# A change to a kernel

A Trainium2 kernel in Tile. Each change is traced through the code before it is run; then its result is given, and at the end why.

## The inputs

From the reference program:

~~~python
D_MODEL = 1024
BATCH = 1
SEQ = 512
DEPTH = 1
DEC_BATCH = 8
DEC_SEQ = 4
PAST_LEN = 4096
PAGE_SIZE = 128
HG_HEADS = 4
HG_DK = 128
HG_DV = 128
HG_CHUNK = 64
MLA_HEADS = 4
QK_NOPE = 128
QK_ROPE = 64
V_DIM = 128
Q_LORA = 768
KV_LORA = 256
ROPE_THETA = 10000.0
Q_BLOCK = 128
D_FF = 2816
EPS = 1e-6
HG_KW = HG_HEADS * HG_DK
HG_WIDTH = HG_HEADS * HG_DV
MLA_WIDTH = MLA_HEADS * V_DIM
MIX_WIDTH = HG_WIDTH + MLA_WIDTH
IN_SIZES = (HG_KW, HG_KW, HG_WIDTH, HG_WIDTH, Q_LORA, KV_LORA, QK_ROPE)
IN_WIDTH = sum(IN_SIZES)
IN_OFFSETS = [int(v) for v in np.cumsum(IN_SIZES)[:-1]]
N_NORMS = 6
kernel_name = "hymba_hgrn2_mla_macaron_step"
_drawn_inputs = setup_inputs
def setup_inputs(seed: int = 0) -> dict:
    key = jax.random.key(seed)
    ks = jax.random.split(key, 20)
    n_pages = PAST_LEN // PAGE_SIZE
    n_used = DEC_BATCH * n_pages
    n_pool = (5 * n_used) // 4
    nrm = lambda k, shape, s: jax.random.normal(k, shape, dtype=jnp.float32) * s
    page_table = jax.random.permutation(ks[5], n_pool)[:n_used].reshape(DEC_BATCH, n_pages).astype(jnp.int32)
    return {
        "x_prompt": nrm(ks[0], (BATCH, SEQ, D_MODEL), 1.0),
        "x_sample": nrm(ks[1], (DEC_BATCH, DEC_SEQ, D_MODEL), 1.0),
        "cache_kv_latent": nrm(ks[2], (DEPTH, n_pool, PAGE_SIZE, KV_LORA), 1.0),
        "cache_k_rope": nrm(ks[3], (DEPTH, n_pool, PAGE_SIZE, QK_ROPE), 1.0),
        "state_hgrn": nrm(ks[4], (DEPTH, DEC_BATCH, HG_HEADS, HG_DK, HG_DV), 0.5),
        "page_table": page_table,
        "hgrn_lb_logits": nrm(ks[6], (DEPTH + 1, HG_KW), 0.5),
        "norm_g": 1.0 + nrm(ks[7], (DEPTH, N_NORMS, D_MODEL), 0.1),
        "w_ffn_gate": nrm(ks[8], (DEPTH, 2, D_MODEL, D_FF), D_MODEL ** -0.5),
        "w_ffn_up": nrm(ks[9], (DEPTH, 2, D_MODEL, D_FF), D_MODEL ** -0.5),
        "w_ffn_down": nrm(ks[10], (DEPTH, 2, D_FF, D_MODEL), D_FF ** -0.5),
        "w_in": nrm(ks[11], (DEPTH, D_MODEL, IN_WIDTH), D_MODEL ** -0.5),
        "q_norm_g": 1.0 + nrm(ks[12], (DEPTH, Q_LORA), 0.1),
        "w_q_up": nrm(ks[13], (DEPTH, Q_LORA, MLA_HEADS, QK_NOPE + QK_ROPE), Q_LORA ** -0.5),
        "kv_norm_g": 1.0 + nrm(ks[14], (DEPTH, KV_LORA), 0.1),
        "w_kv_up": nrm(ks[15], (DEPTH, KV_LORA, MLA_HEADS, QK_NOPE + V_DIM), KV_LORA ** -0.5),
        "hg_norm_g": 1.0 + nrm(ks[16], (DEPTH, HG_DV), 0.1),
        "w_out": nrm(ks[17], (DEPTH, MIX_WIDTH, D_MODEL), MIX_WIDTH ** -0.5),
    }
def setup_inputs(seed=0):
    import zlib
    import numpy as np
    out = dict(_drawn_inputs(seed))
    spreads = {}
    factors = {'cache_k_rope': 3.51, 'q_norm_g': 3.498}
    for name, (base, spread) in spreads.items():
        noise = np.random.default_rng([zlib.crc32(name.encode()), seed]).standard_normal(out[name].shape)
        drawn = base * np.exp(spread * noise) if base else spread * noise
        out[name] = __import__('jax').numpy.asarray(drawn.astype(out[name].dtype))
    for name, factor in factors.items():
        out[name] = (out[name] * factor).astype(out[name].dtype)
    return out
~~~

## The kernel

This version passes the check below. Parts that the changes do not touch are left out, as marked.

~~~python
import numpy as np
from contextlib import ExitStack, contextmanager
import concourse.bass as bass
import concourse.tile as tile
from concourse import mybir
from concourse._compat import with_exitstack
F32 = mybir.dt.float32
F32R = mybir.dt.float32r
BF16 = mybir.dt.bfloat16
I32 = mybir.dt.int32
U8 = mybir.dt.uint8
AF = mybir.ActivationFunctionType
ALU = mybir.AluOpType
AX = mybir.AxisListType
P = 128
D = 1024
KD = D // P
TP = 512
NB = 8
NT = 4
TS = NB * NT
T = TP + TS
HS = (256, T - 256)
HM = max(HS)
DFF = 2816
NF = DFF // P
FCH = (((0, 8), (8, 7), (15, 7)), ((0, 6), (6, 6), (12, 5), (17, 5)))
NH = 4
R = 256
RD = 64
QL = 768
KQ = QL // P
PAST = 4096
PAGE = 128
NPG = PAST // PAGE
ROWS = 8
NBLK = PAST * NB // (P * ROWS)
EPS = 1e-6
SCALE = 1.0 / float(np.sqrt(192.0))
NEG = -1e30
STAG = 4
PJ, PJU = ((0, 0, 0, 0), (2, 2, 2, 9)), 0
NPS, PRT = {"ps": 4, "acc": 4, "pr": 1}, "ps"
USQ, PPOOL = (), 2
JOBS = (0, 1, 2, 6, 7, 8, 3, 4, 5)
CQ, NST = (0, 0, 0, 0, 3), 3
FILL = (3, (6,), 8)
PTB, PEB, QNB = 2, 2, 1
QB, DRATE = 1, 0.8
KHB, STB = 2, 1
NAT_D, NAT_N = 8, 8
POOL_D, POOL_M, POOL_N, POOL_E, POOL_F = 4, 4, 4, 0, 4
LEVELS = (64, 32, 16, 8, 4, 2, 1)
C_ID, C_COS, C_SIN, C_RST, C_CAUS, C_NEW, C_VB, C_P8 = np.cumsum([0, 128, T, T, T, 128, TS, NB]).tolist()
C_W = C_P8 + 1
V_QG, V_KVG, V_HGG, V_LB = 48, 54, 56, 57
V_N = 65
def _constants():
    cf = np.zeros((P, C_W), np.float32)
    p = np.arange(P)
    cf[:, C_ID : C_ID + P] = np.eye(P, dtype=np.float32)
    pos = np.concatenate([np.arange(TP), PAST + np.tile(np.arange(NT), NB)]).astype(np.float32)
    half = RD // 2
# ... lines 64 to 67 left out
    t = np.arange(T)
    cf[:, C_RST : C_RST + T] = np.where(t < TP, t % P != 0, t % NT != 0)[None, :]
    cf[:, C_CAUS : C_CAUS + P] = np.where(p[None, :] <= p[:, None], 0.0, NEG)
    qb, qt = p // (NT * NH), (p // NH) % NT
    s = np.arange(TS)
    ok = (s[None, :] // NT == qb[:, None]) & (s[None, :] % NT <= qt[:, None])
    cf[:, C_NEW : C_NEW + TS] = np.where(ok, 0.0, NEG)
    cf[:, C_VB : C_VB + NB] = p[:, None] // NT == np.arange(NB)[None, :]
    cf[:, C_P8] = p % 16
    cm = np.zeros((P, len(LEVELS) + 1, P), np.float32)
    for i, m in enumerate(LEVELS):
        blk = p // (2 * m)
        up = (p // m) % 2
        cm[:, i] = (blk[:, None] == blk[None, :]) & (up[:, None] == 0) & (up[None, :] == 1)
    cm[:, len(LEVELS)] = np.eye(P, dtype=np.float32)
    return cf, cm
@with_exitstack
# ... lines 85 to 89 left out
):
    nc = tc.nc
    sb = ctx.enter_context(tc.tile_pool(name="sb", bufs=1))
    act = ctx.enter_context(tc.tile_pool(name="act", bufs=1))
    pp = ctx.enter_context(tc.tile_pool(name="pp", bufs=1, space=bass.MemoryType.PSUM))
    dr = ctx.enter_context(tc.tile_pool(name="dr", bufs=1, space=bass.MemoryType.DRAM))
    cur = [sb]
    nc.scalar.preload_act_table_set("natural_log_exp_and_others")
    halves = (slice(0, HS[0]), slice(HS[0], T))
    BOTH = (0, 1)
    def mk(shape, dt, tag, bufs=1, pool=None):
        return (pool or cur[-1]).tile(shape, dt, name=tag, tag=tag, bufs=bufs)
    @contextmanager
    def scope(name):
        with tc.tile_pool(name=name, bufs=1, reuse_waits="tile") as p_:
            cur.append(p_)
            yield p_
            cur.pop()
    def ps(name, tag="ps"):
        return pp.tile([P, 512], F32, name=name, tag=tag, bufs=NPS[tag])
    def f32(ap):
        return ap.bitcast(F32)
    def actslot(name, x, dt=F32, shape=None):
        return mk(shape or [P, KD, HS[x]], dt, name + "ab"[x], pool=act)
    ident = mk([P, P], F32, "ident")
    nc.scalar.dma_start(ident, cf[:, C_ID : C_ID + P])
    h = [actslot("h", x) for x in BOTH]
    def hslices(lo, n):
        out = []
        for x in BOTH:
            o = halves[x].start
            a, b = max(lo, o), min(lo + n, halves[x].stop)
            if a < b:
                out.append((x, slice(a - o, b - o), slice(a - lo, b - lo)))
        return out
# ... lines 125 to 184 left out
    def gcol(j):
        return gv[:, j : j + 1]
    def split(hi, lo, src):
        nc.scalar.copy(hi, src)
        nc.vector.tensor_tensor(lo, src, f32(hi), op=ALU.subtract)
    def tmp(tag, n, bufs=2, pool=sb):
        return mk([P, HM], F32, tag, bufs, pool=pool)[:, :n]
    def sumsq_pe(srcs):
        n = srcs[0].shape[-1]
        pr = ps("pr", PRT)
        for k, s in enumerate(srcs):
            q = tmp("sq1", n)
            nc.scalar.activation(q, s, AF.Square)
            nc.tensor.matmul(pr[:, :n], ones, q, start=k == 0, stop=k == len(srcs) - 1)
        return pr[:, :n]
    def sumsq(srcs, eng=None):
        n = srcs[0].shape[-1]
        acc = tmp("ssq", n)
        for k, s in enumerate(srcs):
            if k == 0:
                nc.scalar.activation(acc, s, AF.Square)
            else:
                q = tmp("sq1", n)
                nc.scalar.activation(q, s, AF.Square)
                (eng or nc.vector).tensor_tensor(acc, acc, q, op=ALU.add)
        return allsum(acc)
    def allsum(acc):
        pr = ps("pr", PRT)
        n = acc.shape[-1]
        nc.tensor.matmul(pr[:, :n], ones, acc, start=True, stop=True)
        return pr[:, :n]
    def rstd(out, ss, n, r=None):
        t = tmp("rs_t", out.shape[-1])
        if r is None:
            nc.scalar.activation(t, ss, AF.Ln, scale=1.0 / n, bias=epst)
            nc.scalar.activation(out, t, AF.Exp, scale=-0.5)
        else:
            nc.vector.tensor_tensor(t, r, r, op=ALU.mult)
            nc.vector.scalar_tensor_tensor(t, ss, 1.0 / n, t, op0=ALU.mult, op1=ALU.mult)
            nc.scalar.activation(t, t, AF.Ln, scale=1.0, bias=epst)
            nc.scalar.activation(t, t, AF.Exp, scale=-0.5)
            nc.vector.tensor_tensor(out, t, r, op=ALU.mult)
    def scaled_split(hi, lo, src, g):
        nc.scalar.mul(hi, src, g)
        nc.vector.scalar_tensor_tensor(lo, src, g, f32(hi), op0=ALU.mult, op1=ALU.subtract)
    def make_u(norm, x):
        h_ = actslot("uh", x, F32R)
        l_ = actslot("ul", x, F32R)
        r = tmp("rn" + "ab"[x], HS[x], 1)
        for k in range(KD):
            scaled_split(h_[:, k], l_[:, k], h[x][:, k], gcol(norm * 8 + k))
        rstd(r, (sumsq_pe if norm in USQ else sumsq)([h[x][:, k] for k in range(KD)]), D)
        return h_, l_, r
    wcnt = [0, 0]
    def weight(srcs, kt, bufs=0):
        w = mk([P, 8, P], F32, "wraw", 3, pool=sb)
        if bufs:
            wh = mk([P, 8, P], F32R, "whx", STAG, pool=st)
            wl = mk([P, 8, P], F32R, "wlx", STAG, pool=st)
        else:
            wh = mk([P, 8, P], F32R, "wh", 2, pool=sb)
            wl = mk([P, 8, P], F32R, "wl", 2, pool=sb)
        n = P // len(srcs)
        for i, s in enumerate(srcs):
            nc.sync.dma_start(w[:, :kt, i * n : (i + 1) * n], s)
        wcnt[0] += 1
        nc.scalar.copy(wh[:, :kt], w[:, :kt])
        eng = nc.gpsimd if wcnt[1] and wcnt[0] % POOL_D < wcnt[1] else nc.vector
        eng.tensor_tensor(wl[:, :kt], w[:, :kt], f32(wh[:, :kt]), op=ALU.subtract)
        return wh, wl, kt
    def mm3(out, pairs):
        n = 0
        last = 3 * len(pairs) - 1
        for (ah, al), (bh, bl) in pairs:
            for a, b in ((ah, bh), (ah, bl), (al, bh)):
                nc.tensor.matmul(out, a, b, start=n == 0, stop=n == last)
                n += 1
    def gemm(wt, act_):
        wh, wl, kt = wt
        acc = ps("acc", "acc")
        n = act_[0].shape[-1]
        mm3(acc[:, :n], [((wh[:, k], wl[:, k]), (act_[0][:, k], act_[1][:, k])) for k in range(kt)])
        return acc[:, :n]
    def wcols(w, k0, kt, c0, n=P):
        return w[k0 * P : (k0 + kt) * P, c0 : c0 + n].rearrange("(k p) f -> p k f", p=P)
    def scale_sq(acc, mT, d, g, norm):
        q = acc if d == 0 else tmp("sq1", acc.shape[-1])
        nc.scalar.activation(q, mT[:, d], AF.Square)
        if d:
            nc.vector.tensor_tensor(acc, acc, q, op=ALU.add)
        nc.scalar.mul(mT[:, d], mT[:, d], g[:, norm * 8 + d : norm * 8 + d + 1])
    def post(x, mT, acc, r):
        s = tmp("s_post", HS[x])
        rstd(s, allsum(acc), D, r)
        yield
        for k in range(0, KD, 2):
            ks = slice(k, k + 2)
            eng = nc.gpsimd if KD - k <= PPOOL else nc.vector
            eng.tensor_tensor(mT[:, ks], mT[:, ks], s[:, None, :].broadcast_to([P, 2, HS[x]]), op=ALU.mult)
            eng.tensor_tensor(h[x][:, ks], h[x][:, ks], mT[:, ks], op=ALU.add)
    def sigmoid(out, z):
        nc.scalar.activation(out, z, AF.Exp, scale=-1.0)
        nc.scalar.activation(out, out, AF.Ln, bias=ones[:, :1])
        nc.scalar.activation(out, out, AF.Exp, scale=-1.0)
    def ffn(i, n_pre, n_post, xs, after=None, pre=None):
        pool = cur[-1]
        yield
        u = pre or {x: make_u(n_pre, x) for x in xs}
        r2 = {}
        for x in xs:
            r2[x] = u[x][2]
        yield
        mT = {x: actslot("m", x) for x in xs}
        ends = []
        for c, (f0, nf) in enumerate(FCH[i]):
            hh = {x: mk([P, FCH[i][0][1], HS[x]], F32R, "hh" + "ab"[x], pool=pool) for x in xs}
            hl = {x: mk([P, FCH[i][0][1], HS[x]], F32R, "hl" + "ab"[x], pool=pool) for x in xs}
            for j in range(nf):
                f = f0 + j
                wg_ = weight([wcols(w_g[i], 0, KD, f * P)], KD)
                ga = {x: gemm(wg_, u[x]) for x in xs}
                wu_ = weight([wcols(w_u[i], 0, KD, f * P)], KD)
                up = {x: gemm(wu_, u[x]) for x in xs}
                for x in xs:
                    s = tmp("sil", HS[x], 3, pool)
                    t = tmp("sit", HS[x], 2, pool)
                    nc.vector.tensor_tensor(s, ga[x], r2[x], op=ALU.mult)
                    sigmoid(t, s)
                    nc.vector.tensor_tensor(s, s, t, op=ALU.mult)
                    nc.vector.tensor_tensor(s, s, up[x], op=ALU.mult)
                    split(hh[x][:, j], hl[x][:, j], s)
                yield
            last = c == len(FCH[i]) - 1
            if last:
                sacc = {x: tmp("ssm" + "ab"[x], HS[x], 1, pool) for x in xs}
            groups = [(d,) for d in range(KD)] if not last or len(xs) == 1 else [(d,) for d in range(KD - STAG)] + [tuple(range(KD - STAG, KD))]
            for grp in groups:
                wts = {d: weight([wcols(w_d[i], f0, nf, d * P)], nf, bufs=len(grp) > 1) for d in grp}
                for x in xs:
                    for d in grp:
                        acc = gemm(wts[d], (hh[x], hl[x]))
                        if c == 0:
                            nc.scalar.copy(mT[x][:, d], acc)
                        else:
                            nc.vector.tensor_tensor(mT[x][:, d], mT[x][:, d], acc, op=ALU.add)
                        if last:
                            scale_sq(sacc[x], mT[x], d, gq, n_post)
                    if last and grp is groups[-1]:
                        ends.append((x, post(x, mT[x], sacc[x], u[x][2])))
                        next(ends[-1][1])
                yield
        for x, p in ends:
            next(p, None)
            if after:
                after(x)
    stg = ExitStack()
    st = stg.enter_context(tc.tile_pool(name="st", bufs=1, side="right", reuse_waits="tile"))
    with scope("ffn0"):
        U = [None, None]
        hsp = [dr.tile([P, KD, HS[x]], F32, name="hsp%d" % x, tag="hsp%d" % x) for x in BOTH]
        def pre_mix(x):
            nc.sync.dma_start(hsp[x], h[x])
            U[x] = make_u(2, x)
        for _ in ffn(0, 0, 1, BOTH, pre_mix):
            pass
    wcnt[1] = POOL_M
    oT = [actslot("m", x) for x in BOTH]
    def unspill(x):
        h[x] = mk([P, KD, HS[x]], F32, ("q0", "hb")[x], pool=act)
        nc.sync.dma_start(h[x], hsp[x])
    dK = ctx.enter_context(tc.tile_pool(name="dk", bufs=1))
    qsT = mk([P, 3, NB, NT, NH], F32, "qsT", pool=dK)
    kss = mk([P, 3, TS], F32, "kss", pool=dK)
    cns = mk([TS, R], F32, "cns", pool=dK)
    q2 = qsT.rearrange("p j b t h -> p j (b t h)")
    def project(x):
        unspill(x)
        oh = actslot("uh", x, F32R)
        ol = actslot("ul", x, F32R)
        for k in range(KD):
            split(oh[:, k], ol[:, k], oT[x][:, k])
        yield
        mT = actslot("m", x)
        sacc = tmp("ssp", HS[x], 1, dK)
        for d in range(KD):
            acc = gemm(weight([wcols(w_o, 0, KD, d * P)], KD), (oh, ol))
            nc.scalar.copy(mT[:, d], acc)
            scale_sq(sacc, mT, d, gv, 3)
            yield
        yield from post(x, mT, sacc, None)
    def store(x):
        for i in range(5):
            n = P if i < 4 else TS
            for x_, src, dst in hslices(i * P, n):
                if x_ != x:
                    continue
                m = src.stop - src.start
                yt = mk([P, D], F32, "yt", 2)
                for q in range(2):
                    py = ps("py")
                    for k in range(4):
                        nc.tensor.transpose(py[:m, k * P : (k + 1) * P], h[x][:, 4 * q + k, src], ident)
                    nc.scalar.copy(yt[:m, q * 512 : (q + 1) * 512], py[:m])
                nc.sync.dma_start(y_p[i * P + dst.start : i * P + dst.stop, :] if i < 4 else y_s, yt[:m])
    with scope("mix") as mx_:
        Kh = mk([P, 3, T], F32R, "ha", pool=act)
        zkv = mk([P, 3, T], F32, "hb", pool=act)
        zc, krz = zkv[:, :2], zkv[:, 2]
        trig = mk([P, NH * HS[1]], F32, "trig")[:, : 2 * T].rearrange("p (i t) -> p i t", i=2)
        nc.scalar.dma_start(trig, cf[:, C_COS : C_COS + 2 * T].rearrange("p (i t) -> p i t", i=2))
        cosT, sinT = trig[:, 0], trig[:, 1]
        Cnh = mk([P, 4, R], F32R, "Cnh")
        Cnl = mk([P, 4, R], F32R, "Cnl")
        q0 = mk([P, 2, KQ, HS[0]], F32R, "q0", pool=act)
        q1 = mk([P, 2, KQ, HS[1]], F32R, "q1")
        qh, ql = (q0[:, 0], q1[:, 0]), (q0[:, 1], q1[:, 1])
        s_q = [mk([P, HS[x]], F32, "s_q%d" % x) for x in BOTH]
        def zgemm(srcs):
            w = weight(srcs, KD)
            return [gemm(w, U[x]) for x in BOTH]
        def cq(j, a, x):
            scaled_split(qh[x][:, j], ql[x][:, j], a, gcol(V_QG + j))
            q = tmp("sq1", HS[x])
            nc.scalar.activation(s_q[x] if j == 0 else q, a, AF.Square)
            if j:
                nc.vector.tensor_tensor(s_q[x], s_q[x], q, op=ALU.add)
        def kvz(j, a, x):
            nc.scalar.copy(zkv[:, j, halves[x]], a)
        def job(i):
            if i < KQ:
                return [wcols(w_in, 0, KD, 2048 + i * P)], cq, i
            i -= KQ
            if i < 2:
                return [wcols(w_in, 0, KD, 2816 + i * P)], kvz, i
            return [wcols(w_in, 0, KD, 3072, RD)] * 2, kvz, i
        jobs = iter(JOBS)
        def more(n):
            for i in [i for _, i in zip(range(n), jobs)]:
                srcs, ev, j = job(i)
                for x, a in enumerate(zgemm(srcs)):
                    ev(j, a, x)
        first = [(weight(srcs, KD, True), ev, j) for srcs, ev, j in (job(next(jobs)) for _ in range(NST))]
        for x in BOTH:
            for w, ev, j in first:
                ev(j, gemm(w, U[x]), x)
        stg.close()
        def rope(dst, src):
            sw = mk([P, T], F32, "rp_sw")
            for a in range(4):
                b = a ^ 1
                nc.scalar.copy(sw[32 * a : 32 * a + 32], src[32 * b : 32 * b + 32])
            nc.vector.tensor_tensor(sw, sw, sinT, op=ALU.mult)
            nc.vector.tensor_tensor(dst, src, cosT, op=ALU.mult)
            nc.vector.tensor_tensor(dst, dst, sw, op=ALU.add)
        def hgrn(hd):
            def zcol(z, off):
                a = zgemm([wcols(w_in, 0, KD, off + hd * P)])
                for x, hs in enumerate(halves):
                    nc.vector.tensor_tensor(z[:, hs], a[x], U[x][2], op=ALU.mult)
            q = mk([P, T], F32, "g_q", 2)
# ... lines 445 to 473 left out
            A = mk([P, 4, P], F32, "g_A")
# ... lines 475 to 477 left out
            for l, m in enumerate(LEVELS + (0,)):
                if m:
                    n = (T if m <= 2 else TP) // (2 * m)
                    E = mk([P, T], F32, "g_E", 2)
                    X = mk([P, T], F32, "g_X", 2)
                    def v4(t):
                        return t[:, : n * 2 * m].rearrange("p (n t m) -> p n t m", t=2, m=m)
# ... lines 485 to 524 left out
            S = None
            for c in range(4):
# ... lines 527 to 537 left out
                S = S2
# ... lines 539 to 567 left out
        with scope("at2"):
# ... lines 569 to 575 left out
            Q = [(qh[x], ql[x]) for x in BOTH]
            with scope("kv"):
# ... lines 578 to 600 left out
                for j in range(2):
                    split(uvh[:, j], uvl[:, j], wv[:, j])
                more(9)
                for x in BOTH:
                    rstd(s_q[x], allsum(s_q[x]), QL, U[x][2])
                for g in range(2):
                    w = weight([wq[:, :, 2 * g + i, P:] for i in range(2)], KQ)
                    a = [gemm(w, Q[x]) for x in BOTH]
                    qz = mk([P, T], F32, "qz")
                    for x, hs in enumerate(halves):
                        nc.vector.tensor_tensor(qz[:, hs], a[x], s_q[x], op=ALU.mult)
                    qr = mk([P, T], F32, "qr")
                    rope(qr, qz)
                    split(qrh[:, g], qrl[:, g], qr)
                    for i in range(2):
                        nc.scalar.copy(qsT[0:RD, 2, :, :, 2 * g + i], qr[i * RD : (i + 1) * RD, TP:].rearrange("p (b t) -> p b t", b=NB))
                cna = mk([P, 5, R + RD], F32, "uha", pool=act)
                for i in range(5):
                    n = P if i < 4 else TS
                    po = ps("po")
                    for j, (s, m) in enumerate(((ckT[:, 0], P), (ckT[:, 1], P), (krT[0:RD], RD))):
                        nc.tensor.transpose(po[:n, j * P : j * P + m], s[:, i * P : i * P + n], ident[:m, :m])
                    cn = cna[:, i]
                    nc.scalar.copy(cn[:n], po[:n, : R + RD])
                    if i < 4:
                        split(Cnh[:, i], Cnl[:, i], cn[:, :R])
                    else:
                        nc.vector.tensor_copy(cns, cn[:n, :R])
                    dst = (ckv_p[i * P : (i + 1) * P], kr_p[i * P : (i + 1) * P]) if i < 4 else (ckv_s, kr_s)
                    nc.sync.dma_start(dst[0], cn[:n, :R])
                    nc.sync.dma_start(dst[1], cn[:n, R:])
                for j in range(2):
                    nc.vector.tensor_copy(kss[:, j], ckT[:, j, TP:])
                nc.vector.tensor_copy(kss[0:RD, 2], krT[0:RD, TP:])
            att = ExitStack()
            att.enter_context(scope("at3"))
            qlt = {}
            qnb = mk([P, NH, HS[1]], F32, "trig", pool=mx_)
            def prep(hd):
                w = weight([wq[:, :, hd, :P]], KQ)
                a = [gemm(w, Q[x]) for x in BOTH]
                qn = tmp("qn", HS[0], QNB, cur[-1])
                nc.vector.tensor_tensor(qn, a[0], s_q[0], op=ALU.mult)
                nc.vector.tensor_tensor(qnb[:, hd], a[1], s_q[1], op=ALU.mult)
                absorb(hd, 0, qn)
            def absorb(hd, x, qn):
                n = HS[x]
                qnh = mk([P, HM], F32R, "qnh", QNB)[:, :n]
                qnl = mk([P, HM], F32R, "qnl", QNB)[:, :n]
                split(qnh, qnl, qn)
                if hd % 2 == 0:
                    qlt[x, hd // 2] = actslot(("ul", "uh")[hd // 2], 1, F32R, [P, 2, 2, 2, n])
                qlr = qlt[x, hd // 2][:, hd % 2]
                for j in range(2):
                    a = ps("acc", "acc")
                    js = slice(j * P, (j + 1) * P)
                    mm3(a[:, :n], [((ukh[:, hd, js], ukl[:, hd, js]), (qnh, qnl))])
                    split(qlr[:, 0, j], qlr[:, 1, j], a[:, :n])
                    if x == 1:
                        nc.scalar.copy(qsT[:, j, :, :, hd], a[:, n - TS : n].rearrange("p (b t) -> p b t", b=NB))
            def soft(hd, x):
                qlr = qlt[x, hd // 2][:, hd % 2]
                qlh, qll = qlr[:, 0], qlr[:, 1]
                r0 = (hd % 2) * RD
                q0 = 2 * x
                ss, pes = {}, {}
                for qt in (q0, q0 + 1):
                    qs = slice(qt * P, (qt + 1) * P)
                    ls = slice((qt - q0) * P, (qt - q0 + 1) * P)
                    N = (qt + 1) * P
                    s = ss[qt] = ps("s")
                    n = 0
                    for j in range(3):
                        if j < 2:
                            qq = (qlh[:, j, ls], qll[:, j, ls])
                            kk = (Kh[:, j, :N], Kl[:, j, :N])
                        else:
                            qq = (qrh[r0 : r0 + RD, hd // 2, qs], qrl[r0 : r0 + RD, hd // 2, qs])
                            kk = (Kh[r0 : r0 + RD, 2, :N], Kl[r0 : r0 + RD, 2, :N])
                        for a_, b_ in ((0, 0), (0, 1), (1, 0)):
                            nc.tensor.matmul(s[:, :N], qq[a_], kk[b_], start=n == 0, stop=False, skip_group_check=True)
                            n += 1
                    nc.tensor.matmul(s[:, qt * P : N], idb, causb, start=False, stop=True, skip_group_check=True)
                for qt in (q0, q0 + 1):
                    N = (qt + 1) * P
                    s = ss[qt]
                    mx = mk([P, 1], F32, "mx", 2, pool=sb)
                    nc.vector.tensor_reduce(mx, s[:, :N], axis=AX.X, op=ALU.max)
                    nc.vector.tensor_scalar_mul(mx, mx, -SCALE)
                    pe = pes[qt] = mk([P, TP], F32, "pe", PEB)
                    sm = mk([P, 1], F32, "sm", 2, pool=sb)
                    nc.scalar.activation(pe[:, :N], s[:, :N], AF.Exp, scale=SCALE, bias=mx, accum_out=sm)
                    nc.vector.reciprocal(sm, sm)
                    nc.vector.tensor_scalar_mul(pe[:, :N], pe[:, :N], sm)
                return pes
            def value(hd, x, pes):
                q0 = 2 * x
                PTh = mk([P, 4, 2 * P], F32R, "PTh", PTB)
                PTl = mk([P, 4, 2 * P], F32R, "PTl", PTB)
                for qt in (q0, q0 + 1):
                    tp = ps("tp")
                    for k in range(qt + 1):
                        nc.tensor.transpose(tp[:, k * P : (k + 1) * P], pes[qt][:, k * P : (k + 1) * P], ident)
                    ds = slice((qt - q0) * P, (qt - q0 + 1) * P)
                    split(PTh[:, : qt + 1, ds], PTl[:, : qt + 1, ds], tp.rearrange("p (k t) -> p k t", k=4)[:, : qt + 1])
                olh = mk([P, 2, 2 * P], F32R, "olh")
                oll = mk([P, 2, 2 * P], F32R, "oll")
                for j in range(2):
                    o = ps("o")
                    n = 0
                    js = slice(j * P, (j + 1) * P)
                    for k in range(q0 + 2):
                        lo = P if k == q0 + 1 else 0
                        for a_, b_ in ((Cnh, PTh), (Cnh, PTl), (Cnl, PTh)):
                            nc.tensor.matmul(o[:, lo : 2 * P], a_[:, k, js], b_[:, k, lo:], start=n == 0, stop=n == 3 * q0 + 5, skip_group_check=True)
                            n += 1
                    split(olh[:, j], oll[:, j], o[:, : 2 * P])
                yield
                o = ps("o")
                mm3(o[:, : 2 * P], [((uvh[:, j, hd], uvl[:, j, hd]), (olh[:, j], oll[:, j])) for j in range(2)])
                nc.scalar.copy(oT[x][:, NH + hd, : 2 * P], o[:, : 2 * P])
            pend = []
            def flush():
                for g in pend:
                    next(g, None)
                pend.clear()
            def attend(hd, x, mid=None):
                sv = soft(hd, x)
                if mid:
                    mid()
                flush()
                v = value(hd, x, sv)
                next(v)
                pend.append(v)
            for hd in range(NH):
                prep(hd)
            for hd in range(NH):
                attend(hd, 0, (lambda: absorb(hd - 2, 1, qnb[:, hd - 2])) if hd >= 2 else None)
            flush()
            pj = project(0)
            next(pj)
            def mid(hd):
                if hd < 2:
                    absorb(hd + 2, 1, qnb[:, hd + 2])
                for _ in range(PJ[0][hd]):
                    next(pj, None)
            for hd in range(NH):
                attend(hd, 1, lambda: mid(hd))
                for _ in range(PJ[1][hd]):
                    next(pj, None)
            if PJU:
                u4 = make_u(4, 0)
            flush()
            if not PJU:
                u4 = make_u(4, 0)
            att.close()
    def start(g):
        next(g)
        return g
    ffa = ExitStack()
    ffa.enter_context(scope("ffa"))
    gb = ffn(1, 4, 5, (0,), pre={0: u4})
    next(gb)
    with scope("dec"):
        o3 = mk([P, 3, 2, P], F32, "o3")
        L3 = mk([P, 3, P], F32, "L3")
        m3 = mk([P, 3, P], F32, "m3")
        qbd = [mk([P, 10, P], F32R, "qbd%d" % i) for i in range(QB)]
        for q in qbd:
            nc.gpsimd.memset(f32(q), 0.0)
        qrep = mk([P, 10, P], F32, "qrep")
        cbs = mk([P, 2, 2, 2, R], F32R, "cbs"), mk([P, 2, 2, 2, R], F32R, "hb", pool=act)
        cbuf = [cbs[i % 2][:, i // 2] for i in range(4)]
        def decode_prep():
            for j in range(10):
                for g in range(4):
                    src = q2[(j % 4) * 32 : (j % 4) * 32 + 32, j // 4]
                    if g % 2:
                        nc.scalar.copy(qrep[g * 32 : g * 32 + 32, j], src)
                    else:
                        nc.vector.tensor_copy(qrep[g * 32 : g * 32 + 32, j], src)
        def decode_new():
            s = ps("s")
            for j in range(3):
                kk = P if j < 2 else RD
                nc.tensor.matmul(s[:, :TS], q2[:kk, j], kss[:kk, j], start=j == 0, stop=False)
            nc.tensor.matmul(s[:, :TS], idb, newb, start=False, stop=True)
            mx = mk([P, 1], F32, "mx", 2, pool=sb)
            nc.vector.tensor_reduce(mx, s[:, :TS], axis=AX.X, op=ALU.max)
            mxb = mk([P, 2, P], F32, "mxb")
            nc.vector.tensor_copy(mxb[:, 0], mx.broadcast_to([P, P]))
            mxs = mk([P, 1], F32, "mxs")
            nc.vector.tensor_scalar_mul(mxs, mx, -SCALE)
            pn = mk([P, TS], F32, "pn")
            sm = mk([P, 1], F32, "sm", 2, pool=sb)
            nc.scalar.activation(pn, s[:, :TS], AF.Exp, scale=SCALE, bias=mxs, accum_out=sm)
            nc.vector.tensor_copy(mxb[:, 1], sm.broadcast_to([P, P]))
            b_ = ps("b")
            for i in range(2):
                nc.tensor.matmul(b_[:, i * P : (i + 1) * P], mxb[:, i], ident, start=True, stop=True)
            nc.vector.tensor_copy(m3[:, 2], b_[:, :P])
            nc.vector.tensor_copy(L3[:, 2], b_[:, P : 2 * P])
            tp = ps("tp")
            nc.tensor.transpose(tp[:TS, :P], pn, ident)
            pnT = mk([TS, P], F32, "pnT")
            nc.vector.tensor_copy(pnT, tp[:TS, :P])
            o = ps("o")
            for j in range(2):
                nc.tensor.matmul(o[:, j * P : (j + 1) * P], cns[:, j * P : (j + 1) * P], pnT, start=True, stop=True)
            nc.vector.tensor_copy(o3[:, 2], o.rearrange("p (j q) -> p j q", j=4)[:, :2])
        slots = ("uhb", "ulb", "ha")
        def decode():
            for b in range(NB):
                q = qbd[b % QB]
                bs = slice(b * 16, b * 16 + 16)
                for g in range(4):
                    gs = slice(g * 32, g * 32 + 32)
                    split(q[gs, :, g * 32 : g * 32 + 16], q[gs, :, g * 32 + 16 : g * 32 + 32], qrep[gs, :, bs])
                for i in range(2):
                    s = ps("s")
                    craws = []
                    for g in range(2):
                        blk = 4 * b + 2 * i + g
                        craw = mk([P, ROWS, R], F32, slots[blk % 3], pool=act)
                        craws.append(craw)
                        rraw = mk([P, ROWS, RD], F32, "rraw", 2)
                        off = bass.IndirectOffsetOnAxis(ap=idx[:, blk : blk + 1], axis=0)
                        nc.gpsimd.indirect_dma_start(craw.rearrange("p a r -> p (a r)"), None, pool_c, off)
                        nc.gpsimd.indirect_dma_start(rraw.rearrange("p a r -> p (a r)"), None, pool_r, off)
                        native = (4 * b + 2 * i + g) % NAT_D < NAT_N
                        kh = mk([P, ROWS, 10, 32], F32 if native else F32R, "kh", KHB)
                        if native:
                            nc.vector.transpose(kh[:, :, :8].rearrange("p a j k -> p a (j k)"), craw)
# ... lines 834 to 839 left out
                        for e in range(2):
                            es = slice(4 * e, 4 * e + 4)
                            kr = mk([P, 4, 320], F32, "kr")
                            nc.vector.transpose(kr[:, :, :R], craw[:, es])
                            nc.vector.transpose(kr[:, :, R:], rraw[:, es])
                            kv_ = kr.rearrange("p a (j k) -> p a j k", k=32)
                            split(kh[:, es], kl[:, es], kv_)
                        n = 0
                        for j in range(10):
# ... lines 849 to 865 left out
                    nc.tensor.matmul(pb[:, :16], ones[:16, :], dg, start=True, stop=True)
                    mb = m3[:, i, bs]
                    nc.vector.tensor_copy(mb, pb[:, :16])
                    nc.vector.tensor_tensor(s1, s1, mb[:, None, :].broadcast_to([P, 16, 16]), op=ALU.subtract)
                    nc.scalar.activation(s1, s1, AF.Exp, scale=SCALE)
                    pq = mk([P, 16, 32], F32R, "pq", STB)
                    split(pq[:, :, :16], pq[:, :, 16:], s1)
                    yield
                    o = ps("o")
                    for c in range(16):
                        if c % 2 == 0:
                            ch, cl = (cbuf[(c // 2) % 4][:, i] for i in range(2))
                            split(ch, cl, craws[c // 8][:, c % 8 : c % 8 + 2])
                        last = c == 15
                        nc.tensor.matmul(o[:32, :R], pq[:, c], ch[:, c % 2], start=c == 0, stop=False, skip_group_check=True)
# ... lines 881 to 887 left out
                    for g in range(4):
                        nc.scalar.copy(o3[g * 32 : g * 32 + 32, i, :, bs], ofv[:, :, g])
                        nc.scalar.copy(L3[g * 32 : g * 32 + 32, i, bs], of[:, 8])
                    yield
        def decode_end():
            uvf = actslot("uh", 1, F32, [P, 2, NH, P])
            for j in range(2):
                nc.sync.dma_start(uvf[:, j], w_kv[j * P : (j + 1) * P].rearrange("p (h c) -> p h c", h=NH)[:, :, P:])
            mM = mk([P, P], F32, "mM")
            nc.vector.tensor_tensor(mM, m3[:, 0], m3[:, 1], op=ALU.max)
# ... lines 898 to 901 left out
            nc.vector.tensor_tensor(mM, L3[:, 0], L3[:, 1], op=ALU.add)
            nc.vector.tensor_tensor(mM, mM, L3[:, 2], op=ALU.add)
            nc.vector.reciprocal(mM, mM)
            nc.vector.tensor_tensor(m3, m3, mM[:, None, :].broadcast_to([P, 3, P]), op=ALU.mult)
            for i in range(3):
                nc.vector.tensor_tensor(o3[:, i], o3[:, i], m3[:, i : i + 1].broadcast_to([P, 2, P]), op=ALU.mult)
            nc.vector.tensor_tensor(o3[:, 0], o3[:, 0], o3[:, 1], op=ALU.add)
            nc.vector.tensor_tensor(o3[:, 0], o3[:, 0], o3[:, 2], op=ALU.add)
            ov = o3[:, 0].rearrange("p j (b t h) -> p j h (b t)", b=NB, t=NT)
            o = ps("o")
            for hd in range(NH):
                for j in range(2):
                    nc.tensor.matmul(o[:, hd * TS : (hd + 1) * TS], uvf[:, j, hd], ov[:, j, hd], start=j == 0, stop=j == 1)
            nc.vector.tensor_copy(oT[1][:, NH:, HS[1] - TS :], o[:, :P].rearrange("p (h t) -> p h t", h=NH))
        wcnt[1] = POOL_N
        decode_prep()
        decode_new()
        ga = decode()
        na, nb = 4 * 16, int((22 + 32) * DRATE)
        ia = ib = 0
        while ia < na:
            if ia * nb <= ib * na:
                next(ga, None)
                ia += 1
            else:
                next(gb, None)
                ib += 1
        for _ in ga:
            pass
        decode_end()
    wcnt[1] = POOL_E
    def tail_a():
        yield from gb
        store(0)
    with scope("fin"):
        gB = ffn(1, 4, 5, (1,))
        next(gB)
        ta = tail_a()
        def fill(n):
            for _ in range(n):
                next(ta, None)
        gp = project(1)
        next(gp)
        fill(FILL[0])
        for d, _ in enumerate(gp):
            fill(d in FILL[1])
        next(gB)
        wcnt[1] = POOL_F
        fill(FILL[2])
        wcnt[1] = POOL_E
        for _ in ta:
            pass
        for _ in gB:
# ... lines 955 to 957 left out
_OUTS = [
    ((TP, D), (1, TP, D)), ((TS, D), (NB, NT, D)),
    ((TP, R), (1, 1, TP, R)), ((TP, RD), (1, 1, TP, RD)), ((NH, P, P), (1, 1, NH, P, P)),
    ((TS, R), (1, NB, NT, R)), ((TS, RD), (1, NB, NT, RD)), ((NB, NH, P, P), (1, NB, NH, P, P)),
]
def _arrays(inputs):
# ... lines 964 to 966 left out
    return {
        "x_p": g["x_prompt"].reshape(TP, D),
        "x_s": g["x_sample"].reshape(TS, D),
        "pool_c": g["cache_kv_latent"].reshape(-1, ROWS * R),
        "pool_r": g["cache_k_rope"].reshape(-1, ROWS * RD),
        "state": g["state_hgrn"].reshape(NB, NH, P, P),
        "ptl": np.ascontiguousarray(np.repeat(g["page_table"].reshape(NBLK, 8), 16, axis=1).T),
        "vecs": np.ascontiguousarray(vecs),
# ... lines 975 to 977 left out
        "w_in": g["w_in"].reshape(D, -1),
        "w_q": g["w_q_up"].reshape(QL, NH * 192),
        "w_kv": g["w_kv_up"].reshape(R, NH * 256),
        "w_o": g["w_out"].reshape(D, D),
        "cf": cf,
        "cm": cm,
    }
def kernel(**inputs):
# ... lines 986 to 990 left out
    args = [nc.dram_tensor(n, a.shape, mybir.dt.from_np(a.dtype), kind="ExternalInput").ap() for n, a in arrays.items()]
    for i, (shape, _) in enumerate(_OUTS):
        args.append(nc.dram_tensor(f"out_{i}", shape, F32, kind="ExternalOutput").ap())
# ... lines 994 to 998 left out
~~~

## The check

Each version is built for the chip and then run in the instruction-level simulator with its race detector on. The run must end, and the outputs must be finite and agree with the reference within bounds. A version can fail by a data race, a semaphore race, a deadlock, NaN or inf, wrong values, a read of memory that it has not written, or a refusal by the build. The simulator fills memory that was never written with NaN and refuses most reads of bytes that still belong to an earlier tile. Tile gives a tile its slot at its first write; tiles of one tag take their slots in the order in which the code first writes them, while other ready work may be reordered; a deadlock over slots is found when the kernel is built.

## Change 1, to the kernel above

~~~diff
--- before.py
+++ after.py
@@ -39,13 +39,15 @@
 SCALE = 1.0 / float(np.sqrt(192.0))
 NEG = -1e30
 STAG = 4
-PJ, PJU = ((0, 0, 0, 0), (2, 2, 2, 9)), 0
+PJ, DORD = (0, 0, 0, 0, 2, 2, 2, 2), "jdjun"
+DP = 6
+PJ0, LOOK = 4, 1
 NPS, PRT = {"ps": 4, "acc": 4, "pr": 1}, "ps"
 USQ, PPOOL = (), 2
 JOBS = (0, 1, 2, 6, 7, 8, 3, 4, 5)
 CQ, NST = (0, 0, 0, 0, 3), 3
 FILL = (3, (6,), 8)
-PTB, PEB, QNB = 2, 2, 1
+PTB, PEB, QNB = 1, 2, 1
 QB, DRATE = 1, 0.8
 KHB, STB = 2, 1
 NAT_D, NAT_N = 8, 8
@@ -289,7 +291,7 @@
     def ffn(i, n_pre, n_post, xs, after=None, pre=None):
         pool = cur[-1]
         yield
-        u = pre or {x: make_u(n_pre, x) for x in xs}
+        u = {x: make_u(n_pre, x) for x in xs} if pre is None else pre
         r2 = {}
         for x in xs:
             r2[x] = u[x][2]
@@ -396,7 +398,7 @@
         Cnh = mk([P, 4, R], F32R, "Cnh")
         Cnl = mk([P, 4, R], F32R, "Cnl")
         q0 = mk([P, 2, KQ, HS[0]], F32R, "q0", pool=act)
-        q1 = mk([P, 2, KQ, HS[1]], F32R, "q1")
+        q1 = mk([P, 2, KQ, HS[1]], F32R, "q1", pool=dK)
         qh, ql = (q0[:, 0], q1[:, 0]), (q0[:, 1], q1[:, 1])
         s_q = [mk([P, HS[x]], F32, "s_q%d" % x) for x in BOTH]
         def zgemm(srcs):
@@ -663,7 +665,9 @@
                 qlh, qll = qlr[:, 0], qlr[:, 1]
                 r0 = (hd % 2) * RD
                 q0 = 2 * x
-                ss, pes = {}, {}
+                ss = {}
+                pe_t = mk([P, 896], F32, "pe", PEB)
+                pes = {q0: pe_t[:, : (q0 + 1) * P], q0 + 1: pe_t[:, (q0 + 1) * P : (2 * q0 + 3) * P]}
                 for qt in (q0, q0 + 1):
                     qs = slice(qt * P, (qt + 1) * P)
                     ls = slice((qt - q0) * P, (qt - q0 + 1) * P)
@@ -687,7 +691,7 @@
                     mx = mk([P, 1], F32, "mx", 2, pool=sb)
                     nc.vector.tensor_reduce(mx, s[:, :N], axis=AX.X, op=ALU.max)
                     nc.vector.tensor_scalar_mul(mx, mx, -SCALE)
-                    pe = pes[qt] = mk([P, TP], F32, "pe", PEB)
+                    pe = pes[qt]
                     sm = mk([P, 1], F32, "sm", 2, pool=sb)
                     nc.scalar.activation(pe[:, :N], s[:, :N], AF.Exp, scale=SCALE, bias=mx, accum_out=sm)
                     nc.vector.reciprocal(sm, sm)
@@ -724,61 +728,63 @@
                 for g in pend:
                     next(g, None)
                 pend.clear()
-            def attend(hd, x, mid=None):
-                sv = soft(hd, x)
-                if mid:
-                    mid()
+            for hd in range(NH):
+                prep(hd)
+            dq = mk([P, 2, KQ * HS[1]], F32R, "q1", pool=dK)
+            qbd = [dq[:, 0, : 10 * P].rearrange("p (j q) -> p j q", j=10)]
+            qrep = f32(dq[:, 1, : 10 * P]).rearrange("p (j q) -> p j q", j=10)
+            nc.gpsimd.memset(f32(qbd[0]), 0.0)
+            def decode_prep():
+                for j in range(10):
+                    for g in range(4):
+                        src = q2[(j % 4) * 32 : (j % 4) * 32 + 32, j // 4]
+                        if g % 2:
+                            nc.scalar.copy(qrep[g * 32 : g * 32 + 32, j], src)
+                        else:
+                            nc.vector.tensor_copy(qrep[g * 32 : g * 32 + 32, j], src)
+            def qsplit(b):
+                q = qbd[b % QB]
+                bs = slice(b * 16, b * 16 + 16)
+                for g in range(4):
+                    gs = slice(g * 32, g * 32 + 32)
+                    split(q[gs, :, g * 32 : g * 32 + 16], q[gs, :, g * 32 + 16 : g * 32 + 32], qrep[gs, :, bs])
+            heads = [(hd, x) for x in BOTH for hd in range(NH)]
+            pe_ = [soft(*heads[i]) for i in range(LOOK)]
+            pj = None
+            for i, (hd, x) in enumerate(heads):
+                if i == PJ0:
+                    pj = project(0)
+                    next(pj)
+                if i + LOOK < len(heads):
+                    pe_.append(soft(*heads[i + LOOK]))
+                k = i + LOOK - 2
+                if 0 <= k < NH:
+                    absorb(k, 1, qnb[:, k])
                 flush()
-                v = value(hd, x, sv)
+                v = value(hd, x, pe_[i])
                 next(v)
                 pend.append(v)
-            for hd in range(NH):
-                prep(hd)
-            for hd in range(NH):
-                attend(hd, 0, (lambda: absorb(hd - 2, 1, qnb[:, hd - 2])) if hd >= 2 else None)
+                if i == DP:
+                    decode_prep()
+                    qsplit(0)
+                for _ in range(PJ[i]):
+                    next(pj, None)
             flush()
-            pj = project(0)
-            next(pj)
-            def mid(hd):
-                if hd < 2:
-                    absorb(hd + 2, 1, qnb[:, hd + 2])
-                for _ in range(PJ[0][hd]):
-                    next(pj, None)
-            for hd in range(NH):
-                attend(hd, 1, lambda: mid(hd))
-                for _ in range(PJ[1][hd]):
-                    next(pj, None)
-            if PJU:
-                u4 = make_u(4, 0)
-            flush()
-            if not PJU:
-                u4 = make_u(4, 0)
             att.close()
     def start(g):
         next(g)
         return g
     ffa = ExitStack()
     ffa.enter_context(scope("ffa"))
-    gb = ffn(1, 4, 5, (0,), pre={0: u4})
+    u4 = {}
+    gb = ffn(1, 4, 5, (0,), pre=u4)
     next(gb)
     with scope("dec"):
         o3 = mk([P, 3, 2, P], F32, "o3")
         L3 = mk([P, 3, P], F32, "L3")
         m3 = mk([P, 3, P], F32, "m3")
-        qbd = [mk([P, 10, P], F32R, "qbd%d" % i) for i in range(QB)]
-        for q in qbd:
-            nc.gpsimd.memset(f32(q), 0.0)
-        qrep = mk([P, 10, P], F32, "qrep")
         cbs = mk([P, 2, 2, 2, R], F32R, "cbs"), mk([P, 2, 2, 2, R], F32R, "hb", pool=act)
         cbuf = [cbs[i % 2][:, i // 2] for i in range(4)]
-        def decode_prep():
-            for j in range(10):
-                for g in range(4):
-                    src = q2[(j % 4) * 32 : (j % 4) * 32 + 32, j // 4]
-                    if g % 2:
-                        nc.scalar.copy(qrep[g * 32 : g * 32 + 32, j], src)
-                    else:
-                        nc.vector.tensor_copy(qrep[g * 32 : g * 32 + 32, j], src)
         def decode_new():
             s = ps("s")
             for j in range(3):
@@ -813,9 +819,8 @@
             for b in range(NB):
                 q = qbd[b % QB]
                 bs = slice(b * 16, b * 16 + 16)
-                for g in range(4):
-                    gs = slice(g * 32, g * 32 + 32)
-                    split(q[gs, :, g * 32 : g * 32 + 16], q[gs, :, g * 32 + 16 : g * 32 + 32], qrep[gs, :, bs])
+                if b:
+                    qsplit(b)
                 for i in range(2):
                     s = ps("s")
                     craws = []
@@ -914,11 +919,18 @@
                     nc.tensor.matmul(o[:, hd * TS : (hd + 1) * TS], uvf[:, j, hd], ov[:, j, hd], start=j == 0, stop=j == 1)
             nc.vector.tensor_copy(oT[1][:, NH:, HS[1] - TS :], o[:, :P].rearrange("p (h t) -> p h t", h=NH))
         wcnt[1] = POOL_N
-        decode_prep()
-        decode_new()
         ga = decode()
+        for d in DORD:
+            if d == "n":
+                decode_new()
+            elif d == "j":
+                next(pj, None)
+            elif d == "u":
+                u4[0] = make_u(4, 0)
+            else:
+                next(ga)
         na, nb = 4 * 16, int((22 + 32) * DRATE)
-        ia = ib = 0
+        ia, ib = DORD.count("d"), 0
         while ia < na:
             if ia * nb <= ib * na:
                 next(ga, None)
~~~

### Trace

1. The diff, in order.
   - Constants: `PJ` becomes eight entries `(0,0,0,0,2,2,2,2)`; `DORD="jdjun"`, `DP=6`, `PJ0=4` and `LOOK=1` are new; `PTB` goes 2→1.
   - `ffn`: the test becomes `pre is None`.
   - `q1`: pool mix → `dK`, tag "q1".
   - `soft`: both `pe` tiles become slices of one `[P, 896]` tile, `PEB`=2.
   - The attention loop is one loop over eight (head, half) pairs with lookahead. `attend`, `mid` and the calls around `project(0)` are rewritten.
   - `dq` takes tag "q1" again and holds `qbd` and `qrep`; `decode_prep` and `qsplit` move up.
   - `u4` becomes an empty dict filled later.
   - `dec`: old `qbd`/`qrep` go; `decode` skips the split for b=0; the `DORD` loop replaces the two prep calls.

2. `pre`. `ffn(..., pre=u4)` gets `{}`, which is not None, so it is kept. The first `next(gb)` stops at the first `yield`, before `u` is formed. `u4[0] = make_u(4, 0)` runs in the `DORD` loop, ahead of any further `next(gb)`. `u[x][2]` therefore exists when read.

3. `q1` and `dq`. `q1` is `[P,2,6,288]` F32R, 13824 bytes per partition; `dq` is `[P,2,1728]`, the same size. The last readers of `q1` are the `gemm(w, Q[x])` calls of `prep(0..3)`, all placed before `nc.gpsimd.memset(f32(qbd[0]), 0.0)`. One slot is enough, since Tile holds the memset for the release. 10·128 = 1280 ≤ 1728, so the views fit. `memset` zeroes all of `qbd`, and `qsplit` fills only the diagonal blocks. GpSimd writing SBUF is legal.

4. Space. At `at3` the move of `q1` is neutral; `PTh`/`PTl` lose 2·4096 bytes and `pe` grows from 2·2048 to 2·3584, a net drop of 5120. In `dec`, 13824 is added by `dK` and 10240 leaves with `qbd` and `qrep`, growth of 3584. The full total cannot be formed from the printed lines; growth is small.

5. `pe` slices. x=0: q0=0, slices 0:128 and 128:384, widths 128 and 256, equal to N. x=1: q0=2, slices 0:384 and 384:896, widths 384 and 512, again N. No overlap. `value` transposes only `k < qt+1`, inside N. Two slots: `soft(i+1)` takes the slot of pair i-1, whose transposes were traced in the previous trip. That order holds.

6. `qlt` under lookahead. `absorb(k, 1, ...)` runs at i=k+1. At i=1 it takes "ulb" anew, retiring `qlt[0,0]`, last read by `soft(1,0)`, traced at i=0. At i=3 it retires `qlt[0,1]`, last read by `soft(3,0)` at i=2. `soft(0,1)` is at i=3, after `absorb(0,1)` at i=1; `soft(3,1)` is at i=6, after `absorb(3,1)` at i=4. Every producer precedes its reader here, and `qsT` is complete at i=4, ahead of `decode_prep` at i=6.

7. `project(0)`: is all of `oT[0]` written when it starts? `value` issues its output in two parts. Up to `yield` it makes `olh`/`oll`; only on the second `next` does it run `nc.scalar.copy(oT[x][:, NH + hd, : 2 * P], o[:, : 2 * P])`. That second `next` comes from `flush()`, one trip later.
   - i=0: `flush()` with empty `pend`; `value(0,0)` runs to its yield and is appended.
   - i=1: `flush()` writes `oT[0][:, 4]`.
   - i=3: `flush()` writes `oT[0][:, 6]`; `value(3,0)` runs to its yield and stays in `pend`.
   - i=4: the first statement is `if i == PJ0: pj = project(0); next(pj)`. `flush()` comes further down the same trip.

8. What that `next(pj)` does: `unspill(0)`, then `for k in range(KD): split(oh[:, k], ol[:, k], oT[x][:, k])` with k=0..7, then `yield`. At k=7 the ScalarE copy and the VectorE subtract read `oT[0][:, 7]`, 256 columns. The writer of index 7 = NH+3 is the tail of `value(3,0)`, still in `pend`. The earlier version had `flush()` between the first-half loop and `pj = project(0)`; in the new one no `flush()` stands between i=3's append and this call.

9. Could another line write `oT[0][:, 7]` first? The only printed writes at indices 4..7 of `oT[0]` are the copies in `value`; the one at the end of `decode_end` is `oT[1]`. The body of `hgrn` is partly left out, so its lines are not seen; its head index runs over the other four by the layout `NH + hd`. Tile's dependencies do not help: they follow trace order, so the later copy is tracked as a write after this read, and the read has no producer.

10. What those bytes hold: `oT[0]` is `actslot("m", 0)`, tag "ma", one slot, previously the `mT` of `ffn0`. Index 7 was last written under that earlier tile, so the read meets bytes that the current tile never wrote.

11. Does the build stop earlier on slots? The new `mT` of `project(0)` also takes "ma", first written at the end of trip i=4 (`PJ[4]=2`), after the flush that writes `oT[0][:, 7]`. Its release is reachable, and no cycle forms. `PTh` with one slot is refilled after the matmuls of the previous `value`, traced a trip before. `olh` is refilled after `flush()`.

12. Remaining places. After its first step `project` has eight `d` yields, taken by `PJ`, then `post`'s yield at the first "j" and its end at the second "j", so `h[0]` is finished before "u". "d" runs before "n", with `qsplit(0)` already traced and `if b:` skipping only b=0. `decode_new` writes index 2 of `m3`, `L3` and `o3`, apart from index 0 and 1 of `decode`. These close.

13. Weighing: one fault, certain on every schedule, because it is fixed by trace order: `project(0)` reads `oT[0][:, 7]` before the pending `value(3,0)` writes it. The simulator should refuse it as bytes of an earlier tile or unwritten memory, ahead of any value comparison. A finite wrong result is the less likely form. The forecast is a failure by a read of unwritten data.

Verdict before the run: it reads memory that it has not written, or goes out of bounds (chance of passing: 4 in 100).

### Result

The version read memory that it had not written, or went out of bounds.

~~~text
RuntimeError: Attempt to read data for sbuf tensor ma_4705 (id: 408) accessed memory that's potentially conflicting with
  - ma_298 (line 103, id: 58)
~~~

## Trying a fix

Step 9 found this fault, with steps 7, 8 and 10 giving its order. The message's read is of `ma_4705`, the tile of `oT[0]`; `ma_298`, line 103, is the earlier "ma" tile. The repair has to drain `pend` before `project(0)` starts; the `PJ0` branch is its only call.

~~~diff
--- before.py
+++ after.py
@@ -754,4 +754,5 @@
             for i, (hd, x) in enumerate(heads):
                 if i == PJ0:
+                    flush()
                     pj = project(0)
                     next(pj)
~~~

The added `flush()` runs the tail of `value(3,0)`, so the copy into `oT[0][:, 7]` precedes every split in `project(0)`. The later `flush()` of that trip finds `pend` empty, and `value(0,1)` still joins it afterwards. No tile is added. The last `flush()` still serves `oT[1]`. What remains is a second fault behind the first. Chance of passing: 87 in 100.

The patched version passed the check.

The pass confirms that index 7 was the fault and that `dec` has the space and slots it needs. The patch cures it: every part of the change stays, and `pj` still starts at i=4. The tail of `value(3,0)` is now traced ahead of `soft(1,1)`. No other printed place needs the same mend: `project(1)` follows the last `flush()` and `decode_end()`. The patched version was not run on a chip.

## Why change 1 failed

The deciding rule comes from how Tile tracks dependencies: they follow trace order, so a read traced before its writer does not wait for that writer, and a generator's unfinished tail is not yet traced.

The original kernel was protected by `flush()` standing just before `pj = project(0)`. A chip run would be harmed: the projection would use leftover `ffn0` data for head 3 of the first 256 tokens.

The trace in hindsight. The forecast was right, and steps 7 and 8 decided it. The recounts agree: 13824 bytes for `q1`, a drop of 5120 at `at3`, growth of 3584 in `dec`, and eight `d` yields taken by four trips of two. Step 4 missed one place when it called the growth small: `dK` stays open to the end of the kernel, so `fin` also holds the 13824 bytes of `q1`/`dq`, and there no `qbd` or `qrep` leaves to offset them. The pass of the patched version shows that they fit. Step 9 leaned on the layout `NH + hd` for the left-out part of `hgrn`; the message and the patched version settle that doubt, since the read met bytes of an earlier tile and one `flush()` ahead of the call ended it. Step 13's choice between unwritten and earlier-tile data is settled by the message. The other closures, on `dq`, `u4`, the `pe` slices and the `qlt` order, rest on lines that stand unchanged in the patched version, which passed.

To carry over. When a loop with deferred generators is merged or reordered, list which trip runs each generator's tail and check that every read of a slice is traced after the tail that writes it.
